# A change to a kernel

A Trainium2 kernel in raw Bass. Each change is traced through the code before it is run; then its result is given, and at the end why.

## The inputs

From the reference program:

~~~python
D_MODEL = 1024
BATCH = 1
SEQ = 1024
DEPTH = 1
BRANCH_WIDTH = D_MODEL // 2
N_BRANCHES = 4
CHUNK = 64
CONV_WIDTH = 4
NORM_EPS = 1e-6
HGRN_HEADS = 4
HGRN_EXPAND = BRANCH_WIDTH // HGRN_HEADS
HGRN_FDIM = HGRN_HEADS * HGRN_EXPAND
HGRN_VDIM = BRANCH_WIDTH
HGRN_VHEAD = HGRN_VDIM // HGRN_HEADS
SSD_DINNER = BRANCH_WIDTH
SSD_HEADDIM = 64
SSD_HEADS = SSD_DINNER // SSD_HEADDIM
SSD_GROUPS = 2
SSD_HPG = SSD_HEADS // SSD_GROUPS
SSD_STATE = 64
SSD_CONV_DIM = SSD_DINNER + 2 * SSD_GROUPS * SSD_STATE
GLA_HEADS = 4
GLA_KDIM = BRANCH_WIDTH // 2
GLA_VDIM = BRANCH_WIDTH
GLA_HEAD_K = GLA_KDIM // GLA_HEADS
GLA_HEAD_V = GLA_VDIM // GLA_HEADS
GLA_GATE_RANK = 16
GLA_GATE_NORMALIZER = 16.0
LRU_WIDTH = BRANCH_WIDTH
LRU_BLOCKS = 8
LRU_BLOCK = LRU_WIDTH // LRU_BLOCKS
LRU_C = 8.0
D_FF = ((8 * D_MODEL // 3 + 255) // 256) * 256
D_IN = sum(IN_SPLITS)
F32 = jnp.float32
_first_inputs = first_inputs
_narrow_inputs = first_inputs
DEPTH_2 = 2
D_HEAD = 64
GRID_W = 64
def setup_inputs(seed=0):
    out = dict(first_inputs(seed))
    for name, value in second_inputs(seed + 1).items():
        if name != "x":
            out[name + "_2"] = value
    return out
def setup_inputs(seed=0):
    import zlib
    import numpy as np
    out = dict(_drawn_inputs(seed))
    spreads = {}
    factors = {'gla_gate_b': 3.336,
     'lru_ba': 8.0,
     'lru_bx': 5.877,
     'norm_e_2': 3.571,
     'gq_a_2': 8.0,
     'gk_a_2': 8.0,
     'rpb_a_2': 4.7,
     'gq_b_2': 8.0,
     'gk_b_2': 8.0,
     'g_cq_2': 8.0,
     'g_ckv_2': 7.996,
     'gq_c_2': 8.0,
     'gk_c_2': 8.0,
     'gq_d_2': 21.64,
     'lam_q1_2': 16.159,
     'lam_k1_2': 34.712,
     'lam_k2_2': 42.564,
     'gk_d_2': 8.0,
     'g_sub_d_2': 8.0}
    for name, (base, spread) in spreads.items():
        noise = np.random.default_rng([zlib.crc32(name.encode()), seed]).standard_normal(out[name].shape)
        drawn = base * np.exp(spread * noise) if base else spread * noise
        out[name] = __import__('jax').numpy.asarray(drawn.astype(out[name].dtype))
    for name, factor in factors.items():
        out[name] = (out[name] * factor).astype(out[name].dtype)
    return out
~~~

## The kernel

This version passes the check below. Parts that the changes do not touch are left out, as marked.

~~~python
from contextlib import ExitStack
import itertools
import math
import numpy as np
import concourse.bass as bass
from concourse import mybir
F32 = mybir.dt.float32
F32R = mybir.dt.float32r
I32 = mybir.dt.int32
ALU = mybir.AluOpType
ACT = mybir.ActivationFunctionType
AX = mybir.AxisListType
P = 128
D = 1024
L = 1024
# ... lines 16 to 30 left out
PC = {}
# ... lines 32 to 37 left out
    PC[_name] = _at
    _at += _n
NPAR = _at
# ... lines 41 to 47 left out
def build(nc, a):
    with ExitStack() as ctx:
# ... lines 50 to 54 left out
        H = sb("H", [P, KD, L])
# ... lines 56 to 63 left out
        WR = sb("WR", [P, 4, 8, P])
# ... lines 65 to 68 left out
        PAR = sb("PAR", [P, NPAR])
        SM = sb("SM", [P, 40])
        PS = [ctx.enter_context(nc.psum_tensor(f"ps{i}", [P, L], F32)) for i in range(4)]
        def sem(name):
            return ctx.enter_context(nc.semaphore(name))
        s_cst_in = sem("cst_in")
        s_dve_step = sem("dve_step")
        s_act_step = sem("act_step")
# ... lines 77 to 127 left out
        s_qnewton = sem("qnewton")
        s_kdup = sem("kdup")
        s_hidhi = sem("hidhi")
        s_hidlo = sem("hidlo")
        s_part = sem("part")
# ... lines 133 to 138 stand in the diff
        s_negmax = sem("negmax")
        s_pexp = sem("pexp")
        s_probs = sem("probs")
        s_qbd = sem("qbd")
        s_kz = sem("kz")
# ... lines 144 to 150 left out
        freed = [ctx.enter_context(nc.semaphore(f"freed{i}")) for i in range(4)]
        w_in = [ctx.enter_context(nc.semaphore(f"w_in{i}")) for i in range(4)]
        def A(i):
            return AR[:, i, :]
        def R(i):
            return ARR[i // 4][:, i % 4, :]
        def par(name, j=0, p=P):
            c = PC[name] + j
            return PAR[0:p, c:c + 1]
        def cm(name, p=P, q=P):
            return CST[0:p, CM[name]:CM[name] + q]
        IDENT = cm("ident")
# ... lines 163 to 175 left out
        nw = [0]
        nsplit = [0]
        def bank(name):
            return J[name] % 4
        def turn(name):
# ... lines 181 to 186 stand in the diff
        PROB = {"B": [A(i) for i in (16, 17, 18, 19)], "C": [A(16), A(17), A(24), MSKF]}
        XLEV = [21, 22, 28]
        LX_RAW, LXC, LX_GATE = [17, 24], [23, 25], [16, 26]
        FILL = {1: {0: [("g", 0)], 2: [("v", 0)], 4: [("vt", 0)]},
                2: {-1: [("g", 0)], 0: [("g", 1)], 1: [("v", 0)], 2: [("vt", 0), ("v", 1)], 4: [("vt", 1)]}}
# ... lines 192 to 215 left out
        def _(pe):
# ... lines 217 to 222 left out
            def weight(src, n, m=P, kp=P, nk=8, dup=False):
                w = nw[0]
                nw[0] += 1
                loads.append((src, n, m, kp, nk, dup))
                return w
            def gemm(name, src, rhs, m=P, kp=P, nk=8, dup=False):
                pt, n = opn(name)
                pe.wait_ge(freed[n % 4], n // 4)
                w = weight(src, n, m, kp, nk, dup)
# ... lines 232 to 237 left out
            def three(pt, slot, m, norm):
                for h in range(2):
                    first = norm is not None and h == 0
# ... lines 241 to 299 left out
            def spread(name, roots, heads=1):
                spreads[0] += 1
                pe.wait_ge(s_newton, spreads[0])
                pt, n = opn(name)
                pe.wait_ge(freed[n % 4], n // 4)
                for t in (0, 4, 1, 5, 2, 6, 3, 7):
                    g, i = t // 4, t % 4
                    rows = slice(g * 64, g * 64 + 64)
                    m = P // heads
                    for h in range(heads):
                        row = CST[rows, CE + 2 * i + h:CE + 2 * i + h + 1].to_broadcast([64, m])
                        mm = pe.matmul(pt[h * m:h * m + m, t * P:t * P + P], row, roots[rows, 256:384], start=True, stop=True)
                mm.then_inc(filled[n % 4], 1)
# ... lines 313 to 533 left out
            def run(name, iters, jobs, first=None, norm=None, ready={}):
# ... lines 535 to 554 left out
                with pe.Fori(0, iters) as i:
                    w, ns = w0, ns0
                    for k, (ws, rhs) in enumerate(jobs):
# ... lines 558 to 569 left out
                        for src, nk in ws:
                            if k in ready:
                                pe.wait_ge(s_ys, ready[k])
# ... lines 573 to 621 left out
            def rope(name, mat, x, m=P):
                pe.wait_ge(freed[bank(name)], turn(name))
                pt, n = opn(("rope", cnt["rope"]))
                cnt["rope"] += 1
                pe.wait_ge(freed[n % 4], n // 4)
                for h in range(2):
                    mm = pe.matmul(pt[0:m, h * 512:h * 512 + 512], mat, x[0:m, h * 512:h * 512 + 512],
                                   start=True, stop=True)
                mm.then_inc(filled[n % 4], 1)
            def hn(name, kind, srcs, m=P):
# ... lines 632 to 634 left out
            def hb(heads=1):
                spread(("hb", cnt["hn"] - 1), A(23), heads)
                return ("hb", cnt["hn"] - 1)
# ... lines 638 to 646 left out
            def prep_a(p):
                xgemm(("qa", p), cols(wie, EQA + p * P), norm=3 if p == 0 else None)
                yield
                hn(("qa", p), "w64", [A(22)])
                xgemm(("ka", p), cols(wie, EKA + p * P))
                yield
                hb(2)
                xgemm(("va", p), cols(wie, EVA + p * P))
                yield
                hn(("ka", p), "w64", [A(22)])
# ... lines 657 to 659 left out
                hb(2)
                xgemm(("ga", p), cols(wie, EG + p * P))
                yield
            def prep_bkv():
                xgemm(("kb",), cols(wie, EKB))
                xgemm(("vb",), cols(wie, EVB))
                hn(("kb",), "w64", [A(22)])
                pe.wait_ge(freed[bank(("vb",))], turn(("vb",)))
                transposes(("vbt",), A(27))
                rope(hb(2), cm("pB"), A(10))
                yield
            def prep_b(p):
                xgemm(("qb", p), cols(wie, EQB + p * P))
                yield
                rope(("qb", p), cm("pB"), A(8 + p % 2))
# ... lines 675 to 677 left out
            def prep_c0():
# ... lines 679 to 682 left out
                hn(("cq", 1), "w256", [A(22), A(24)])
                xgemm(("kpe",), cols(wio, OKPE, 32), m=32)
                hb()
                hn(("ckv",), "w128", [A(16)])
                last = hb()
                pe.wait_ge(freed[bank(last)], turn(last))
                yield
            def prep_c(h):
                p = h // 2
                if h % 2:
                    pe.wait_ge(freed[bank(("vc", p))], turn(("vc", p)))
# ... lines 694 to 700 stand in the diff
                gemm(("kc", h), cols(wckv, h * 128, 64, nk=1), rhs=lambda k: A(28), m=64, nk=1)
                yield
# ... lines 703 to 726 stand in the diff
                transposes(("vdt", h), A(27))
                yield
                xgemm(("gd", h), cols(wio, OG + 512 + h * P))
                yield
            def attend_windows(ready):
                nu = 32
                base = cnt["unit"]
                for s in range(nu + LAG + 1):
                    if s < nu:
                        p, u = s // 8, s % 8
                        if u == 0:
                            ready(p)
# ... lines 739 to 775 left out
            def att_a():
                def ready(p):
                    pe.wait_ge(s_qbd, p + 1)
                    pe.wait_ge(s_vs_in, 32 * (p + 1))
                return attend_windows(ready)
            def attend_pairs(kind, q, k, v, ready):
# ... lines 782 to 784 left out
                for s in range(nu + 2):
                    if s < nu:
                        b, p, u = base + s, s // 8, s % 8
                        if u == 0:
                            ready(p)
                        rows = slice(u * P, u * P + P)
                        if kind == "B":
# ... lines 792 to 794 left out
                            for h in range(2):
                                for m, (pt, n) in enumerate(two):
                                    e = slice(m * 64, m * 64 + 64)
                                    mm = pe.matmul(pt[:, h * 512:h * 512 + 512], q(p, m)[e, rows],
# ... lines 799 to 801 left out
                        else:
                            for m in range(2):
                                pt, n = opn(("S", b, m))
                                pe.wait_ge(freed[n % 4], n // 4)
                                for h in range(2):
                                    mm = pe.matmul(pt[:, h * 512:h * 512 + 512], q(p, m)[0:96, rows],
# ... lines 808 to 833 left out
            def att_b():
                def ready(p):
                    pe.wait_ge(s_kdup, 3)
                    pe.wait_ge(s_rope_tmp, 1 + p + 1)
                return attend_pairs("B", lambda p, m: A(8 + p % 2), lambda p, m: A(10 + p // 2),
# ... lines 839 to 845 stand in the diff
            def att_d():
                base = BASE["D"] = cnt["unit"]
                first = cnt["prob"]
                nu = 32
                for s in range(nu + LAG + 5):
# ... lines 851 to 857 stand in the diff
                            pe.wait_ge(freed[n % 4], n // 4)
                        for g in range(2):
                            for m, (pt, n) in enumerate(two):
                                e = slice(m * 64, m * 64 + 64)
                                mm = pe.matmul(pt[:, g * 512:g * 512 + 512], A(8 + h % 2)[e, u * P:u * P + P],
# ... lines 863 to 888 left out
                    if s >= 8 and s % 8 == POST + 1:
                        spread(("odb", s // 8 - 1), A(23))
# ... lines 891 to 898 left out
            def heads_out(name, w, at):
                def ready(i, k):
# ... lines 901 to 904 left out
                for f in range(KD):
                    split_gemm((name, f), cols(w, f * P), KD, lambda k: XH[:, k, :], lambda k: R(k),
                               ready if f == 0 else None)
# ... lines 908 to 913 left out
            mm = pe.matmul(pt[:, 0:2], cm("one", 64), SM[0:64, 30:32], start=True, stop=True)
# ... lines 915 to 931 left out
        def _(sp):
            sp.dma_start(CST[:, :], a["cst"]).then_inc(s_cst_in, 16)
            sp.dma_start(PAR[:, :], a["par"]).then_inc(s_cst_in, 16)
# ... lines 935 to 938 left out
            def load(w, src, m, kp, nk, dup):
                dst = WR[:, w % 4]
                if len(src.shape) == 2:
                    dst = dst[0:kp, 0, 0:m]
                elif src.shape[1] == 2 and src.shape[2] == 64:
                    dst = dst[:, 0, :].rearrange("p (h c) -> p h c", h=2)
                elif dup:
                    dst = dst.rearrange("p k (two c) -> p k two c", two=2)[:, 0:nk, 0, :]
                    sp.dma_start(dst, src).then_inc(s_half_in, 16)
                    dst = WR[:, w % 4].rearrange("p k (two c) -> p k two c", two=2)[:, 0:nk, 1, :]
                    sp.wait_ge(s_half_in, 16 * (dups[0] + 1))
                    dups[0] += 1
                else:
                    dst = dst[:, 0:nk, 0:m]
                sp.dma_start(dst, src).then_inc(w_in[w % 4], 16)
            dups = [0]
            w = 0
            for e in loads:
                if e[0] == "run":
                    _, iters, nj, body = e
                    nb = len(body)
                    def issue(i, kk, prev):
                        src, _, nk = body[kk]
# ... lines 962 to 991 left out
                else:
                    src, n, m, kp, nk, dup = e
# ... lines 994 to 1000 left out
        def _(act):
            done = {}
            def tick(sem):
                done[sem.name] = done.get(sem.name, 0) + 1
                return done[sem.name]
# ... lines 1006 to 1014 left out
            def seeds(name, x):
                logs()
                act.wait_ge(filled[bank(name)], turn(name))
                act.activation(x[:, 0:P], PS[bank(name)][:, 0:P], ACT.Ln, bias=epsc).then_inc(s_act_step, 1)
                act.wait_ge(s_act_step, tick(s_act_step))
                act.activation(x[:, 0:P], x[:, 0:P], ACT.Exp, scale=-0.5).then_inc(s_seed, 1)
# ... lines 1021 to 1028 left out
            def rms(i):
                seeds(("norm", i), A(25))
                if i != 2:
                    for k in range(KD):
                        act.wait_ge(s_normed, i * KD + k + 1)
                        act.activation(XH[:, k, :], A(26 + k % 3), ACT.Copy).then_inc(s_xhi, 1)
# ... lines 1035 to 1054 left out
            act.activation(SM[0:8, 0:1], par("alog", 0, 8), ACT.Exp).then_inc(s_nega, 1)
# ... lines 1056 to 1076 left out
            act.activation(A(1)[0:8, :], A(0)[0:8, :], ACT.Abs).then_inc(s_act_step, 1)
            act.wait_ge(s_act_step, tick(s_act_step))
            act.activation(A(1)[0:8, :], A(1)[0:8, :], ACT.Exp, scale=-1.0).then_inc(s_act_step, 1)
            act.wait_ge(s_act_step, tick(s_act_step))
# ... lines 1081 to 1138 left out
            act.activation(SM[:, 4:8], PAR[:, PC["lam"]:PC["lam"] + 4], ACT.Abs).then_inc(s_act_step, 1)
            act.wait_ge(s_act_step, tick(s_act_step))
            act.activation(SM[:, 4:8], SM[:, 4:8], ACT.Exp, scale=-1.0).then_inc(s_lsp_in, 1)
# ... lines 1142 to 1163 left out
            def gla_q(u):
                act.wait_ge(filled[bank(("q", u))], turn(("q", u)))
                act.activation(A(16), PS[bank(("q", u))][:, :], other(ACT.Silu) if u < 4 else ACT.Copy,
                               scale=1.0 if u < 4 else 0.125).then_inc(freed[bank(("q", u))], 1)
                act.wait_ge(freed[bank(("q", u))], turn(("q", u)))
            def gla_k(u):
                act.wait_ge(filled[bank(("k", u))], turn(("k", u)))
                t = PS[bank(("k", u))]
                if u < 4:
                    act.activation(A(17), t[:, :], other(ACT.Sigmoid), scale=-1.0).then_inc(s_act_step, 1)
                    act.wait_ge(s_act_step, tick(s_act_step))
# ... lines 1175 to 1183 left out
            for u in range(6):
# ... lines 1185 to 1195 left out
                act.activation(A(19), A(18), ACT.Abs).then_inc(s_act_step, 1)
                act.wait_ge(s_act_step, tick(s_act_step))
                act.activation(A(19), A(19), ACT.Exp, scale=-1.0).then_inc(s_act_step, 1)
                act.wait_ge(s_act_step, tick(s_act_step))
# ... lines 1200 to 1204 left out
                for l in range(NLEV):
# ... lines 1206 to 1210 left out
                    for kind, hh in FILL[nh].get(l - 2, ()):
# ... lines 1212 to 1214 left out
                        dst = {"g": [A(26), A(14)], "v": [A(24), A(24)], "vt": [A(25), A(13)]}[kind][hh]
# ... lines 1216 to 1232 left out
                for hh in range(nh):
# ... lines 1234 to 1237 left out
                    act.activation(A(24), t[:, :], ACT.Copy).then_inc(s_act_step, 1)
                    act.wait_ge(s_act_step, tick(s_act_step))
# ... lines 1240 to 1252 left out
            for k in range(4):
# ... lines 1254 to 1263 left out
                act.activation(A(19), PS[bank(("li", k))][:, :], other(ACT.Sigmoid), bias=par("bx", k))\
# ... lines 1265 to 1267 left out
                act.activation(A(21), A(18), other(ACT.Tanh), scale=SM[:, 8 + k:9 + k]).then_inc(s_lru_q, 1)
                act.wait_ge(s_lru_q, tick(s_lru_q))
                act.activation(A(18), A(18), ACT.Exp, scale=SM[:, 12 + k:13 + k]).then_inc(s_lru_q, 1)
                act.wait_ge(s_lru_q, tick(s_lru_q))
                act.wait_ge(s_lru_b, k + 1)
                act.activation(A(21), A(21), other(ACT.Sqrt), scale=2.0).then_inc(s_lru_q, 1)
# ... lines 1274 to 1279 left out
            for b in range(4):
                for k in range(4):
# ... lines 1282 to 1285 left out
                    act.activation(R(16 + 4 * (b % 2) + k), A(4 * b + k), ACT.Copy).then_inc(s_yhi, 1)
                    act.wait_ge(s_yhi, tick(s_yhi))
            for i in range(KD):
                act.wait_ge(s_acc, 2 * KD + i + 1)
                act.activation(R(i), ACC[:, i, :], ACT.Copy).then_inc(s_mhi, 1)
# ... lines 1291 to 1294 left out
            def hidden_high(t, k):
                nu = J[("ffn_in", t // 8)] + 2 * k + 1
                act.wait_ge(freed[nu % 4], nu // 4 + 1)
                act.activation(R(k), A(26 + t % 2), ACT.Copy).then_inc(s_hidhi, 1)
# ... lines 1299 to 1312 left out
            norm_after("ffn_out", 2)
            for k in range(KD):
                act.wait_ge(s_normed, 2 * KD + k + 1)
                square(3, k)
            rms(3)
# ... lines 1318 to 1328 stand in the diff
            def root(name=None):
                act.wait_ge(s_newton, done[s_seed.name])
                if name is None:
                    name = ("hn", cnt["hn"])
                    cnt["hn"] += 1
                seeds(name, A(23))
            def qroot():
# ... lines 1336 to 1342 left out
                act.activation(y, PS[bank(name)][:, 0:16], ACT.Ln, bias=epsc).then_inc(s_act_step, 1)
                act.wait_ge(s_act_step, tick(s_act_step))
                act.activation(y, y, ACT.Exp, scale=-0.5).then_inc(s_qseed, 1)
                act.wait_ge(s_qseed, tick(s_qseed))
            def to_sbuf(name):
                act.wait_ge(filled[bank(name)], turn(name))
                act.activation(A(27), PS[bank(name)][:, :], ACT.Copy).then_inc(freed[bank(name)], 1)
                act.wait_ge(freed[bank(name)], turn(name))
            def to_tokens(name, dst):
                act.wait_ge(filled[bank(name)], turn(name))
                act.activation(dst, PS[bank(name)][:, :], ACT.Copy).then_inc(freed[bank(name)], 1)
                act.wait_ge(freed[bank(name)], turn(name))
            def prep_a(p):
# ... lines 1356 to 1358 left out
                raw(("qa", p), A(8 + p % 2), A(22))
                yield
                root()
                raw(("ka", p), A(10 + p % 2), A(22))
# ... lines 1363 to 1379 left out
            def tables(which):
                act.dma_start(A(25), a["rope"][2 * which]).then_inc(s_tab_in, 16)
                act.dma_start(A(26), a["rope"][2 * which + 1]).then_inc(s_tab_in, 16)
            def gate(name, dst):
                act.wait_ge(filled[bank(name)], turn(name))
                act.activation(dst, PS[bank(name)][:, :], other(ACT.Silu)).then_inc(freed[bank(name)], 1)
                act.wait_ge(freed[bank(name)], turn(name))
                logs()
            def prep_bkv():
                act.wait_ge(s_od_done, 32)
                tables(0)
                raw(("kb",), A(10), A(22))
# ... lines 1392 to 1394 left out
                act.wait_ge(s_rope_tmp, 1)
                for dst, src in ((A(11)[0:64], A(10)[64:128]), (A(11)[64:128], A(10)[64:128]),
                                 (A(10)[64:128], A(10)[0:64])):
                    act.activation(dst, src, ACT.Copy).then_inc(s_kdup, 1)
                    act.wait_ge(s_kdup, tick(s_kdup))
                yield
            def prep_b(p):
                raw(("qb", p), A(8 + p % 2), A(22), gain=par("gqb"))
# ... lines 1403 to 1409 left out
            def prep_c0():
                tables(1)
                for j in range(2):
                    act.wait_ge(filled[bank(("cq", j))], turn(("cq", j)))
                    t = PS[bank(("cq", j))]
                    act.activation(A(18 + j), t[:, :], ACT.Copy).then_inc(s_act_step, 1)
                    act.wait_ge(s_act_step, tick(s_act_step))
                    act.activation(A(22 + 2 * j), t[:, :], ACT.Square)\
                        .then_inc(freed[bank(("cq", j))], 1)
                    act.wait_ge(freed[bank(("cq", j))], turn(("cq", j)))
                raw(("ckv",), A(28), A(16))
# ... lines 1421 to 1435 stand in the diff
                    if p >= 2:
                        last = ("O", BASE["C"] + 8 * (p - 2) + 7)
                        act.wait_ge(freed[bank(last)], turn(last))
                    gate(("gc", p), A(14 + p % 2))
# ... lines 1440 to 1451 stand in the diff
                yield
# ... lines 1453 to 1474 stand in the diff
                yield
                if h >= 2:
                    act.wait_ge(s_od_done, 32 + h - 1)
                gate(("gd", h), A(14 + h % 2))
                yield
            def attend(kind, nu, scale):
                base = cnt["unit"]
                nm = 2 if kind == "D" else 1
                for s in range(nu + LAG + 1 + (4 if kind == "D" else 0)):
                    if s < nu:
                        b = base + s
                        for m in range(nm):
# ... lines 1487 to 1492 left out
                            if kind == "A":
                                for rr in range(2):
                                    act.activation(pr[:, rr * 512:rr * 512 + 512], pr[:, rr * 512:rr * 512 + 512], ACT.Exp,
                                         bias=SM[:, 20 + 2 * (b % 2) + rr:21 + 2 * (b % 2) + rr],
                                         accum_out=SM[:, 24 + 2 * (b % 2) + rr:25 + 2 * (b % 2) + rr]).then_inc((s_pexp if rr else s_act_step), 1)
                                    act.wait_ge((s_pexp if rr else s_act_step), tick((s_pexp if rr else s_act_step)))
                            else:
                                act.activation(pr, PS[J[("S", b, m)] % 4][:, :], ACT.Exp,
                                     scale=RS[s // 8 % 2][:, 2 * (s % 8) + m:2 * (s % 8) + m + 1],
# ... lines 1502 to 1504 left out
                    if LAG <= s < nu + LAG:
# ... lines 1506 to 1509 left out
                        act.activation(A(20 + b % 2), PS[bank(("T", b))][:, :], ACT.Copy)\
# ... lines 1511 to 1516 left out
            def attend_pairs(kind, scale):
                base = cnt["unit"]
                nu = 32
                for s in range(nu + 2):
                    if s < nu:
                        b = base + s
                        for m in range(2):
# ... lines 1524 to 1528 left out
                            act.activation(PROB[kind][i], PS[bank(("S", b, m))][:, :], ACT.Exp, scale=row_scale(kind, s, m),
# ... lines 1530 to 1562 left out
            def high(k, last):
                act.wait_ge(freed[bank(last)], turn(last))
                act.activation(XH[:, k, :], A(k), ACT.Copy).then_inc(s_ehi, 1)
# ... lines 1566 to 1605 left out
        def _(v):
            done = {}
            def tick(sem):
                done[sem.name] = done.get(sem.name, 0) + 1
                return done[sem.name]
            def TT(o, x, y, op):
                return v.tensor_tensor(o, x, y, op)
# ... lines 1613 to 1618 left out
            def add_square(i, k):
                v.wait_ge(s_nsq, i * KD + k + 1)
                TT(A(28), A(28), A(26 + k % 2), ALU.add).then_inc(s_sumsq, 1)
                v.wait_ge(s_sumsq, tick(s_sumsq))
            def newton(name, x):
# ... lines 1624 to 1626 left out
                STT(z, PS[bank(name)][:, 0:P], EPS, y, ALU.add, ALU.mult).then_inc(freed[bank(name)], 1)
# ... lines 1628 to 1630 left out
                STT(x[:, 2 * P:3 * P], z, 1.5, y, ALU.add, ALU.mult).then_inc(s_newton, 1)
                v.wait_ge(s_newton, tick(s_newton))
            def spread(name):
                v.wait_ge(filled[bank(name)], turn(name))
                return PS[bank(name)]
# ... lines 1636 to 1639 left out
            def norm(i, w, then=None):
# ... lines 1641 to 1648 left out
                for k in range(KD):
                    if then is None and k >= 3 and k % 2:
                        v.wait_ge(s_xlo[0], norm_turn(i) * (KD // 2) + (k - 3) // 2 + 1)
                    dst = H[:, k, :] if then is not None else A(26 + k % 3)
                    STT(dst, H[:, k, :], par(w, k), rb[:, :], ALU.mult, ALU.mult).then_inc(s_normed, 1)
# ... lines 1654 to 1663 left out
            def residual_norm(name, i):
                for k in range(KD):
# ... lines 1666 to 1668 left out
                    TT(H[:, k, :], H[:, k, :], PS[n % 4][:, :], ALU.add).then_inc(freed[n % 4], 1)
# ... lines 1670 to 1673 left out
            def conv(src, dst, w, nf, fi, b):
                TS(dst, src, par(w, 3 * nf + fi), par(b, fi), ALU.mult, ALU.add).then_inc(s_dve_step, 1)
                v.wait_ge(s_dve_step, tick(s_dve_step))
                for s in (1, 2, 3):
                    STT(dst[:, s:L], src[:, 0:L - s], par(w, (3 - s) * nf + fi), dst[:, s:L], ALU.mult, ALU.add).then_inc((s_conv if s == 3 else s_dve_step), 1)
# ... lines 1679 to 1689 left out
            STT(A(0)[0:8, :], A(0)[0:8, :], 0.0, A(1)[0:8, :], ALU.max, ALU.add).then_inc(s_dve_step, 1)
# ... lines 1691 to 1730 left out
            for j in range(4):
                v.wait_ge(filled[bank(("sU", j))], turn(("sU", j)))
                t = PS[bank(("sU", j))]
                for i in range(2 if j < 3 else 1):
# ... lines 1735 to 1744 left out
                    TT(sst[:, c + 1, :], sst[:, c + 1, :], t[:, i * 512:i * 512 + 512], ALU.add).then_inc(s_ssd_state, 1)
# ... lines 1746 to 1750 left out
            def ssd_head(h):
# ... lines 1752 to 1758 left out
                TT(tt(A(25)), tt(A(25)), neg, ALU.add).then_inc(s_segm, 1)
# ... lines 1760 to 1768 left out
            for k in range(4):
# ... lines 1770 to 1778 left out
                if k % 2:
# ... lines 1780 to 1784 left out
                    for j in (k - 1, k):
                        STT(A(4 + j), A(8 + j), par("snw", j), rb[:, :], ALU.mult, ALU.mult).then_inc(s_ys, 1)
# ... lines 1787 to 1790 left out
            TS(z, e, 2.0, None, ALU.add).then_inc(s_dve_step, 1)
# ... lines 1792 to 1798 left out
            TS(acc, z2, 2.0 / 13, 2.0 / 11, ALU.mult, ALU.add).then_inc(s_dve_step, 1)
            v.wait_ge(s_dve_step, tick(s_dve_step))
            for o in (9, 7, 5, 3, 1):
                TT(acc, acc, z2, ALU.mult).then_inc(s_dve_step, 1)
                v.wait_ge(s_dve_step, tick(s_dve_step))
                TS(acc, acc, 2.0 / o, None, ALU.add).then_inc(s_dve_step, 1)
# ... lines 1805 to 1807 left out
            TS(e, PAR[:, PC["lam"]:PC["lam"] + 4], -1.0, 0.0, ALU.mult, ALU.max).then_inc(s_dve_step, 1)
            v.wait_ge(s_dve_step, tick(s_dve_step))
            TT(acc, acc, e, ALU.add).then_inc(s_dve_step, 1)
# ... lines 1811 to 1817 left out
            for u in range(6):
# ... lines 1819 to 1828 left out
                for t in range(NT):
                    c = slice(t * P, t * P + P)
                    v.tensor_tensor_scan(A(20)[:, c], CST[:, CONE:CONE + 1].to_broadcast([P, P]), A(18)[:, c],
                                            0.0, ALU.mult, ALU.add).then_inc(s_dve_step, 1)
# ... lines 1833 to 1884 left out
                for c in range(1, NT - 1):
                    el = A(18)[:, c * P + P - 1:c * P + P]
                    STT(s[:, (c + 1) * P:(c + 2) * P], s[:, c * P:c * P + P], el, t[:, c * P:c * P + P],
                           ALU.mult, ALU.add).then_inc((s_g_state if c == NT - 2 else s_dve_step), 1)
# ... lines 1889 to 1892 left out
                for hh in range(nh):
# ... lines 1894 to 1898 left out
                    dst = A(u) if u < 4 else A(8 + 2 * (u - 4) + hh)
                    if u == 5 and hh == 0:
                        v.wait_ge(gate_out[GU[4] % 2], 16 * (GU[4] // 2 + 1))
                    TT(dst, A(24), [A(26), A(14)][hh], ALU.mult).then_inc(s_ys, 1)
# ... lines 1903 to 1907 left out
            for k in range(4):
# ... lines 1909 to 1911 left out
                TS(A(22), A(21), 1.0, None, ALU.add).then_inc(s_dve_step, 1)
# ... lines 1913 to 1922 left out
                v.tensor_tensor_scan(A(22), A(18), A(21), 0.0, ALU.mult, ALU.add).then_inc(s_dve_step, 1)
# ... lines 1924 to 1938 left out
            for b in range(4):
                for i in range(KD):
# ... lines 1941 to 1946 left out
                    if b:
                        TT(ACC[:, i, :], ACC[:, i, :], A(28), ALU.add).then_inc(s_acc, 1)
# ... lines 1949 to 1960 left out
            for g, (t0, nt) in enumerate(GROUPS):
# ... lines 1962 to 1971 left out
                if g == 2:
                    for f in range(KD):
                        v.wait_ge(h_in[f], 32)
                        TT(H[:, f, :], H[:, f, :], A(16 + f), ALU.add).then_inc(s_part, 1)
                        v.wait_ge(s_part, tick(s_part))
                for f in range(KD if g < 2 else 0):
                    n = J[("ffn_out", g, f)]
                    v.wait_ge(filled[n % 4], n // 4 + 1)
                    if g:
                        TT(A(16 + f), A(16 + f), PS[n % 4][:, :], ALU.add).then_inc(freed[n % 4], 1)
# ... lines 1982 to 1987 left out
            cnt = {"hn": 0, "hq": 0, "unit": 0, "rope": 0}
            TT(SM[0:64, 30:31], PAR[0:64, PC["lq1"]:PC["lq1"] + 1], PAR[0:64, PC["lk1"]:PC["lk1"] + 1], ALU.mult).then_inc(s_dve_step, 1)
            v.wait_ge(s_dve_step, tick(s_dve_step))
            TT(SM[0:64, 31:32], PAR[0:64, PC["lq2"]:PC["lq2"] + 1], PAR[0:64, PC["lk2"]:PC["lk2"] + 1], ALU.mult).then_inc(s_lam_e, 1)
            v.wait_ge(s_lam_e, tick(s_lam_e))
            def hn():
                newton(("hn", cnt["hn"]), A(23))
                cnt["hn"] += 1
            def hb(x, g, m=P):
                name = ("hb", cnt["hn"] - 1)
                STT(x[0:m, :], x[0:m, :], g[0:m], spread(name)[0:m, :], ALU.mult, ALU.mult).then_inc(freed[bank(name)], 1)
                v.wait_ge(freed[bank(name)], turn(name))
            def hq(rs, scale):
# ... lines 2001 to 2004 left out
                STT(z, PS[bank(name)][:, 0:16], EPS, y, ALU.add, ALU.mult).then_inc(freed[bank(name)], 1)
# ... lines 2006 to 2008 left out
                STT(z, z, 1.5, y, ALU.add, ALU.mult).then_inc(s_qnewton, 1)
                v.wait_ge(s_qnewton, tick(s_qnewton))
                TS(rs, z, scale).then_inc(s_dve_step, 1)
                v.wait_ge(s_dve_step, tick(s_dve_step))
            def rope(x, m=P):
                i = cnt["rope"]
                cnt["rope"] += 1
                v.wait_ge(filled[bank(("rope", i))], turn(("rope", i)))
                t = PS[bank(("rope", i))]
                TT(A(27)[0:m, :], t[0:m, :], A(26)[0:m, :], ALU.mult)\
                    .then_inc(freed[bank(("rope", i))], 1)
                v.wait_ge(freed[bank(("rope", i))], turn(("rope", i)))
                TT(x[0:m, :], x[0:m, :], A(25)[0:m, :], ALU.mult).then_inc(s_dve_step, 1)
                v.wait_ge(s_dve_step, tick(s_dve_step))
                TT(x[0:m, :], x[0:m, :], A(27)[0:m, :], ALU.add).then_inc(s_rope_tmp, 1)
                v.wait_ge(s_rope_tmp, tick(s_rope_tmp))
            def prep_a(p):
# ... lines 2026 to 2028 left out
                TT(b, b, m, ALU.add).then_inc(s_dve_step, 1)
                v.wait_ge(s_dve_step, tick(s_dve_step))
                yield
                hn()
                yield
                hb(A(8 + p % 2), par("gqa"))
                yield
                hn()
# ... lines 2037 to 2042 stand in the diff
                v.wait_ge(s_tab_in, 32)
                rope(A(10))
                yield
            def prep_b(p):
                yield
                rope(A(8 + p % 2))
                hq(RS[p % 2], 0.125)
                yield
            def prep_c0():
                hn()
                name = ("hb", cnt["hn"] - 1)
                STT(A(18), A(18), par("gcq", 0), spread(name)[:, :], ALU.mult, ALU.mult).then_inc(s_dve_step, 1)
                v.wait_ge(s_dve_step, tick(s_dve_step))
                hb(A(19), par("gcq", 1))
# ... lines 2057 to 2085 stand in the diff
                nm = 2 if kind == "D" else 1
                for s in range(nu + LAG + 1 + (4 if kind == "D" else 0)):
                    if s < nu:
                        b = base + s
                        if kind == "A" and s % 8 == 0:
# ... lines 2091 to 2097 left out
                        for m in range(nm):
                            v.wait_ge(filled[bank(("S", b, m))], turn(("S", b, m)))
                            t = PS[bank(("S", b, m))]
                            if kind == "A":
# ... lines 2102 to 2104 left out
                                for rr in range(2):
                                    r = 2 * (b % 8) + rr
                                    off = min(max(r - 4, 0), 8) - r + 7
                                    step = STT(A(16 + b % 2)[:, rr * 512:rr * 512 + 512], t[:, rr * 512:rr * 512 + 512],
                                           0.125, A(25 + p % 2)[:, off * 64:off * 64 + 512], ALU.mult, ALU.add)
# ... lines 2110 to 2125 left out
                    if LAG + 1 <= s < nu + LAG + 1:
# ... lines 2127 to 2131 left out
                        q = slice((u % 8) * P, (u % 8) * P + P)
# ... lines 2133 to 2136 left out
                        else:
                            gname, g = gate(u)
                            v.wait_ge(freed[bank(gname)], turn(gname))
                            if kind == "A":
                                for hh in range(2):
                                    e = slice(hh * 64, hh * 64 + 64)
# ... lines 2143 to 2154 left out
                    if s < nu:
# ... lines 2156 to 2173 left out
                        elif kind == "D":
# ... lines 2175 to 2178 left out
                            STT(pr, A(17 + (b % 2) * nm), rc[:, 1:2], pr, ALU.mult, ALU.add).then_inc(s_probs, 1)
# ... lines 2180 to 2264 left out
            TS(SM[:, 29:30], SM[:, 29:30], -LAM_INIT, None, ALU.add).then_inc(s_dve_step, 1)
            v.wait_ge(s_dve_step, tick(s_dve_step))
            TS(SM[:, 28:29], par("gsub"), 1.0 - LAM_INIT).then_inc(s_dve_step, 1)
# ... lines 2268 to 2274 left out
            for k in range(KD):
# ... lines 2276 to 2278 left out
                TT(H[:, k, :], H[:, k, :], PS[n % 4][:, :], ALU.add).then_inc(freed[n % 4], 1)
# ... lines 2280 to 2283 left out
            def tick(sem):
                done[sem.name] = done.get(sem.name, 0) + 1
                return done[sem.name]
# ... lines 2287 to 2306 left out
def constants():
# ... lines 2308 to 2338 left out
    rope = np.zeros((6, P, L), np.float32)
# ... lines 2340 to 2342 left out
        for d0, half, ang in starts:
# ... lines 2344 to 2356 left out
def pack(x):
    par = np.zeros((P, NPAR), np.float32)
# ... lines 2359 to 2395 left out
def kernel(**inputs):
# ... lines 2397 to 2409 left out
    cst, msk, rope = constants()
# ... lines 2411 to 2423 left out
~~~

## The check

Each version is built for the chip and then run in the instruction-level simulator with its race detector on. The run must end, and the outputs must be finite and agree with the reference within bounds. A version can fail by a data race, a semaphore race, a deadlock, NaN or inf, wrong values, a read of memory that it has not written, or a refusal by the build. The simulator fills memory that was never written with NaN and refuses most reads of bytes that still belong to an earlier tile. The race detector takes semaphore waits and drains, with what follows from them, as order. Queue order serves between TensorE's matmuls and transposes, except in the row-tile case below; on another engine it does not order a compute instruction's write after an earlier compute instruction's read, whatever the distance. It also counts as data races, when nothing orders them, two engines on one PSUM bank and 32-partition quadrant, reads included; two matmuls from different row tiles of one tiling mode into one bank and quadrant; and two Pool instructions in which different Q7 cores both read or both write the same 16 partitions, the cores being counted from each operand's start partition. A wait on an engine's compute instruction covers its earlier compute instructions. Most reads of SBUF or PSUM bytes last written under another tensor's name are refused, padding included.

## Change 1, to the kernel above

~~~diff
--- before.py
+++ after.py
@@ -133,6 +133,7 @@
         s_ehi = sem("ehi")
         s_elo = sem("elo")
         s_rope_tmp = sem("rope_tmp")
+        s_rot_in = sem("rot_in")
         s_tab_in = sem("tab_in")
         s_vs_in = sem("vs_in")
         s_bias_in = sem("bias_in")
@@ -181,6 +182,8 @@
             return J[name] // 4 + 1
         GU = {}
         BASE = {}
+        CREADY = []
+        DREADY = []
         GROUPS = [(0, 8), (8, 8), (16, 6)]
         RS = [A(23)[:, 544 + 16 * j:560 + 16 * j] for j in range(4)]
         CQ, CK = [8, 9, 4, 5], [10, 11, 6, 7]
@@ -694,7 +697,6 @@
                     transposes(("vct", p), A(27))
                 gemm(("qc", h), cols(wcq, h * 96, 96, nk=2), rhs=lambda k: A(18 + k), m=96, nk=2)
                 yield
-                rope(("qc", h), cm("pC", 96, 96), A(CQ[h % 4]), 96)
                 hq(("qc", h), "w96", 96)
                 if h % 2 == 0:
                     xgemm(("gc", p), cols(wio, OG + p * P))
@@ -703,24 +705,21 @@
                 pe.wait_ge(s_kraw, h + 1)
                 hn(("kc", h), "w96", [A(22)], 96)
                 yield
-                ready = hb()
+                CREADY.append(hb())
                 if h % 2 == 0:
                     src = wckv.rearrange("k (h c) -> k h c", c=128)[:, 2 * p:2 * p + 2, 64:128]
                     gemm(("vc", p), src, rhs=lambda k: A(28), nk=1)
-                rope(ready, cm("pC", 96, 96), A(CK[h % 4]), 96)
                 yield
             def prep_d(h):
                 xgemm(("qd", h), cols(wio, OQD + h * P))
                 yield
-                rope(("qd", h), cm("pD"), A(8 + h % 2))
                 hq(("qd", h), "w64")
                 xgemm(("kd", h), cols(wio, OKD + h * P))
                 yield
                 hn(("kd", h), "w64", [A(22)])
                 yield
-                ready = hb(2)
-                yield
-                rope(ready, cm("pD"), A(10 + h % 2))
+                DREADY.append(hb(2))
+                yield
                 xgemm(("vd", h), cols(wio, OVD + h * P))
                 yield
                 pe.wait_ge(freed[bank(("vd", h))], turn(("vd", h)))
@@ -839,7 +838,9 @@
                                     lambda p, c, m: A(12)[:, c * P + p // 2 * 64:c * P + p // 2 * 64 + 64], ready)
             def att_c():
                 def ready(p):
-                    pe.wait_ge(s_rope_tmp, 5 + 4 * p + 4)
+                    pe.wait_ge(s_rope_tmp, 6 + 2 * p + 2)
+                    for name in CREADY[2 * p:2 * p + 2]:
+                        pe.wait_ge(freed[bank(name)], turn(name))
                     pe.wait_ge(freed[bank(("vct", p))], turn(("vct", p)))
                 return attend_pairs("C", lambda p, m: A(CQ[2 * (p % 2) + m]), lambda p, m: A(CK[2 * (p % 2) + m]),
                                     lambda p, c, m: A(12 + p % 2)[:, c * P + m * 64:c * P + m * 64 + 64], ready)
@@ -851,7 +852,8 @@
                     if s < nu:
                         b, h, u = base + s, s // 8, s % 8
                         if u == 0:
-                            pe.wait_ge(s_rope_tmp, 21 + 2 * h + 2)
+                            pe.wait_ge(s_rope_tmp, 14 + 2 * h + 2)
+                            pe.wait_ge(freed[bank(DREADY[h])], turn(DREADY[h]))
                             pe.wait_ge(freed[bank(("vdt", h))], turn(("vdt", h)))
                         two = [opn(("S", b, m)) for m in range(2)]
                         for pt, n in two:
@@ -1318,11 +1320,18 @@
             act.wait_ge(s_xlo[0], 3 * KD // 2)
             act.wait_ge(s_xlo[1], 3 * KD // 2)
             cnt = {"hn": 0, "hq": 0, "unit": 0, "s": 0, "vs": 0}
-            def raw(name, dst, sq, m=P, gain=1.0):
+            def rotated(dst, src, starts, half):
+                for r in starts:
+                    act.dma_start(dst[r:r + half, :], src[r + half:r + 2 * half, :]).then_inc(s_rot_in, 16)
+                    act.dma_start(dst[r + half:r + 2 * half, :], src[r:r + half, :]).then_inc(s_rot_in, 16)
+            def raw(name, dst, sq, m=P, gain=1.0, turned=None):
                 act.wait_ge(filled[bank(name)], turn(name))
                 t = PS[bank(name)]
                 act.activation(dst[0:m, :], t[0:m, :], ACT.Copy, scale=gain).then_inc(s_act_step, 1)
                 act.wait_ge(s_act_step, tick(s_act_step))
+                if turned is not None:
+                    tmp, starts, half = turned
+                    rotated(tmp, dst, starts, half)
                 act.activation(sq[0:m, :], t[0:m, :], ACT.Square)\
                     .then_inc(freed[bank(name)], 1)
                 act.wait_ge(freed[bank(name)], turn(name))
@@ -1421,15 +1430,26 @@
                 root()
                 act.wait_ge(filled[bank(("kpe",))], turn(("kpe",)))
                 act.activation(A(8)[96:128, :], PS[bank(("kpe",))][0:32, :], ACT.Copy)\
+                    .then_inc(s_act_step, 1)
+                act.wait_ge(s_act_step, tick(s_act_step))
+                act.activation(A(21)[64:96, :], PS[bank(("kpe",))][0:32, :], ACT.Copy)\
                     .then_inc(freed[bank(("kpe",))], 1)
                 act.wait_ge(freed[bank(("kpe",))], turn(("kpe",)))
+                c = PC["gkc"]
+                act.activation(A(21)[64:96, :], A(21)[64:96, :], ACT.Copy, scale=PAR[64:96, c:c + 1]).then_inc(s_act_step, 1)
+                act.wait_ge(s_act_step, tick(s_act_step))
+                rotated(A(27), A(21), (64,), 16)
                 root()
+                act.wait_ge(s_rope_tmp, 6)
+                act.activation(A(9)[96:128, :], A(21)[64:96, :], ACT.Copy).then_inc(s_act_step, 1)
+                act.wait_ge(s_act_step, tick(s_act_step))
                 yield
             def prep_c(h):
                 p = h // 2
                 if h % 2:
                     to_tokens(("vct", p), A(12 + p % 2))
-                raw(("qc", h), A(CQ[h % 4]), A(22), 96, par("gqc", 0, 96))
+                act.wait_ge(s_rope_tmp, 6 + h)
+                raw(("qc", h), A(CQ[h % 4]), A(22), 96, par("gqc", 0, 96), (A(27), (64,), 16))
                 yield
                 qroot()
                 if h % 2 == 0:
@@ -1440,12 +1460,12 @@
                 act.wait_ge(filled[bank(("kc", h))], turn(("kc", h)))
                 t = PS[bank(("kc", h))]
                 kt = A(CK[h % 4])
-                act.activation(kt[0:64, :], t[0:64, :], ACT.Copy).then_inc(s_act_step, 1)
+                act.activation(kt[0:64, :], t[0:64, :], ACT.Copy, scale=par("gkc", 0, 64)).then_inc(s_act_step, 1)
                 act.wait_ge(s_act_step, tick(s_act_step))
                 act.activation(A(22)[0:64, :], t[0:64, :], ACT.Square)\
                     .then_inc(freed[bank(("kc", h))], 1)
                 act.wait_ge(freed[bank(("kc", h))], turn(("kc", h)))
-                act.activation(kt[64:96, :], A(8)[96:128, :], ACT.Copy).then_inc(s_act_step, 1)
+                act.activation(kt[64:96, :], A(9)[96:128, :], ACT.Copy).then_inc(s_act_step, 1)
                 act.wait_ge(s_act_step, tick(s_act_step))
                 act.activation(A(22)[64:96, :], A(8)[96:128, :], ACT.Square).then_inc(s_kraw, 1)
                 act.wait_ge(s_kraw, tick(s_kraw))
@@ -1453,22 +1473,23 @@
                 root()
                 yield
                 if h % 2 == 0:
-                    act.wait_ge(s_rope_tmp, 5 + 2 * h + 2)
+                    act.wait_ge(s_rope_tmp, 6 + h + 1)
                     to_sbuf(("vc", p))
                 yield
             def prep_d(h):
                 if h == 0:
-                    act.wait_ge(s_rope_tmp, 5 + 16)
+                    act.wait_ge(s_rope_tmp, 6 + 8)
                     tables(2)
-                raw(("qd", h), A(8 + h % 2), A(22), gain=par("gqd"))
+                act.wait_ge(s_rope_tmp, 14 + 2 * h)
+                raw(("qd", h), A(8 + h % 2), A(22), gain=par("gqd"), turned=(A(27), (0, 64), 8))
                 yield
                 qroot()
-                raw(("kd", h), A(10 + h % 2), A(22))
+                raw(("kd", h), A(10 + h % 2), A(22), gain=par("gkd"), turned=(A(28), (0, 64), 8))
                 yield
                 root()
                 yield
                 yield
-                act.wait_ge(s_rope_tmp, 21 + 2 * h + 2)
+                act.wait_ge(s_rope_tmp, 14 + 2 * h + 1)
                 to_sbuf(("vd", h))
                 yield
                 to_tokens(("vdt", h), A(12 + h % 2))
@@ -2037,6 +2058,20 @@
                 yield
                 hb(A(10 + p % 2), par("gka"))
                 yield
+            turns = [0]
+            def rotate(x, tmp, ndma, rows=slice(0, P)):
+                turns[0] += 16 * ndma
+                v.wait_ge(s_rot_in, turns[0])
+                TT(tmp[rows, :], tmp[rows, :], A(26)[rows, :], ALU.mult).then_inc(s_dve_step, 1)
+                v.wait_ge(s_dve_step, tick(s_dve_step))
+                TT(x[rows, :], x[rows, :], A(25)[rows, :], ALU.mult).then_inc(s_dve_step, 1)
+                v.wait_ge(s_dve_step, tick(s_dve_step))
+                TT(x[rows, :], x[rows, :], tmp[rows, :], ALU.add).then_inc(s_rope_tmp, 1)
+                v.wait_ge(s_rope_tmp, tick(s_rope_tmp))
+            def kb(x, m=P):
+                name = ("hb", cnt["hn"] - 1)
+                TT(x[0:m, :], x[0:m, :], spread(name)[0:m, :], ALU.mult).then_inc(freed[bank(name)], 1)
+                v.wait_ge(freed[bank(name)], turn(name))
             def prep_bkv():
                 hn()
                 hb(A(10), par("gkb"))
@@ -2057,29 +2092,29 @@
                 hn()
                 hb(A(28), par("gckv"))
                 v.wait_ge(s_tab_in, 64)
+                rotate(A(21), A(27), 2, slice(64, 96))
                 yield
             def prep_c(h):
                 yield
-                rope(A(CQ[h % 4]), 96)
                 hq(RS[h % 4], 96 ** -0.5)
+                rotate(A(CQ[h % 4]), A(27), 2, slice(64, 96))
                 yield
                 hn()
                 yield
-                hb(A(CK[h % 4]), par("gkc"), 96)
-                rope(A(CK[h % 4]), 96)
+                kb(A(CK[h % 4]), 96)
                 yield
             def prep_d(h):
                 yield
                 if h == 0:
                     v.wait_ge(s_tab_in, 96)
-                rope(A(8 + h % 2))
                 hq(RS[h % 2], 0.125)
-                yield
+                rotate(A(8 + h % 2), A(27), 4)
+                yield
+                rotate(A(10 + h % 2), A(28), 4)
                 hn()
                 yield
-                hb(A(10 + h % 2), par("gkd"))
-                yield
-                rope(A(10 + h % 2))
+                kb(A(10 + h % 2))
+                yield
                 yield
             def attend(kind, nu, scale, odst, gate, nv, o0):
                 base = cnt["unit"]
~~~

### Trace

1. The diff in order.
- It adds semaphore `s_rot_in` and the Python lists `CREADY`, `DREADY`.
- PE drops the `rope` matmuls of prep_c and prep_d. `att_c` and `att_d` wait on new `s_rope_tmp` counts and on `freed` of the recorded hb banks.
- ACT gains `rotated`, a set of partition-moving SBUF DMAs, and `raw` may call it.
- prep_c0 puts kpe into A(21)[64:96], scales it, rotates it through A(27), and copies it to A(9)[96:128].
- ACT prep_c and prep_d get gains, new waits, and temporaries A(27) and A(28).
- DVE gains `rotate` and `kb`. prep_c0, prep_c and prep_d use them.

2. `s_rope_tmp` counts. prep_bkv contributes 1 and four prep_b calls contribute 4, giving 5. prep_c0's `rotate` gives 6. Eight prep_c calls give one each: after h=0 it is 7, after h=3 it is 10, after h=7 it is 14. prep_d gives two per head: 16 after h=0, 22 after h=3. `att_c` asks 8 for p=0 and 14 for p=3. `att_d` asks 16 for h=0 and 22 for h=3. All the new constants agree.

3. Key readiness. In prep_c the K tile's last writer is now `kb`, whose `freed` is that of the hb bank. `CREADY[2 * p:2 * p + 2]` holds heads 2p and 2p+1, and PE waits for each. In prep_d, `kb` follows both rotates, and `DREADY[h]` is waited. Query tiles are covered by the rope counts. This closes.

4. kpe arithmetic. Is rotating before the norm the same? The root is one factor per token, and the gain is applied to A(21) before its rotation and to kt[0:64] in its copy. The squares still use raw PSUM and raw A(8)[96:128]. The factor then comes through `kb`. Values agree, and A(9)[96:128] lies outside the 96 rows of CQ[1].

5. Legality. The ACT outputs start at partitions 64 and 96 and the PSUM input at 0. A scalar at PAR[64:96] matches the output's partitions. In prep_c0 and prep_c, DVE `rotate` uses rows 64:96 in all operands, all in one quadrant. DMAs touch SBUF only, with one partition step in dim 0. Nothing is refused.

6. Temporary contents in prep_d. With starts 0 and 64 and half 8, the DMAs write rows 0:16 and 64:80, while DVE multiplies all 128 rows. Other rows of A(27) and A(28) hold earlier values, written under AR. They vanish if the sine table is zero there. The table's filling lines are left out, but `half` 8 suggests partial rotation.

7. DMA semaphore in prep_c0. Two DMAs raise `s_rot_in` to 32, and `rotate(A(21), A(27), 2, ...)` waits for 32. ACT then waits `s_rope_tmp >= 6` before reading A(21) and before any later rotation. That wait follows DVE's DMA wait. Only one group is in flight.

8. prep_c. Each `raw(("qc", h), ...)` is preceded by `act.wait_ge(s_rope_tmp, 6 + h)`. At h=0 the earlier rotate is complete; DVE then waits 64. At h=3 ACT waits 9, so head 2's wait for 128 has passed; head 3 waits 160. At h=7 ACT waits 13 and DVE waits 288. Successive groups are separated. A(27) is later used by `to_sbuf(("vc", p))`, which waits 6+h+1, and `to_tokens` for its transpose precedes the next DMA. This closes.

9. prep_d, buffers. qd's DMAs write A(27) after ACT waits 14+2h, covering both rotates of the earlier head. vd's copy to A(27) waits 14+2h+1, after this head's q rotate. kd's A(28) is free of the previous head's rotate through the 14+2h wait. ckv reading ended with prep_c. Buffer ordering on the printed lines is good.

10. prep_d, semaphore. Can increments from kd's DMAs stand in for qd's? At h=0 `s_rot_in` is 288. ACT `raw(("qd", h), ...)` issues four DMAs that would bring it to 352. After the yield ACT runs `qroot()` and then `raw(("kd", h), ...)`, which issues four more on the same semaphore, up to 416. Between the groups ACT waits for the q statistics and for `filled` of kd. No wait on `s_rot_in` and no wait for `s_rope_tmp` 15 is there.

11. On DVE, `hq(RS[h % 2], 0.125)` comes first and then `rotate(A(8 + h % 2), A(27), 4)` with `v.wait_ge(s_rot_in, 352)`. Does PE's kd projection depend on that rotate? PE issues `hq(("qd", h), "w64")` and `xgemm(("kd", h), ...)` with no rope wait between. The hq statistics are freed by DVE before the rotate. Neither path carries DVE's passage of 352 to ACT. The left-out lines of `qroot` concern the statistics and come before DVE's rotate; they could not wait for it by the printed calls.

12. So ACT may issue kd's four DMAs while DVE has not passed 352. The Trainium skill's DMA page says that completion is not FIFO per issuing engine, and that two DMAs in flight on one semaphore can let a wait pass before the earlier data has landed. With eight in flight, 64 increments toward 352 may mix q and k completions. The wait at 352 can thus be met by different increments, and DVE's read of A(27) is not ordered after all q writes. At h=1 the same happens at 480, and at h=3 at 736. The second wait, 416 at h=0, is sound because it needs all eight.

13. Is an actual delay enough to close this? Attention work lies between the two groups, so the q DMAs will usually have landed. That is timing, not order; the kd increments stay unordered with DVE's wait.

14. Deadlock check. DVE reaches each rotate without needing the later ACT wait that it releases. In prep_c0 the ckv statistics come before both `rotate` and ACT's wait for 6. No cycle appears. The earlier life of A(21) from attention rests partly on left-out lines, and nothing printed shows a conflict.

15. Weighing: arithmetic, counts and buffers close. The remaining fault is the shared `s_rot_in` between q and k groups of prep_d, present on every head. A semaphore race is forecast; the data race on A(27) is its consequence.

Verdict before the run: it fails with a semaphore race (chance of passing: 12 in 100).

### Result

The version failed with a semaphore race.

~~~text
SemaphoreRace: Activation (I-21806) increments semaphore 173:rot_in from 352 to 368 and is not ordered after DVE (I-27480)'s wait for it >= 352, which can be met by Activation (I-21776) (incremented it to 304), Activation (I-21777) (incremented it to 320), Activation (I-21778) (incremented it to 336), Activation (I-21779) (incremented it to 352) and also by Activation (I-21777) (incremented it to 320), Activation (I-21778) (incremented it to 336), Activation (I-21779) (incremented it to 352) and this update: on hardware the wait may pass after either.
~~~

## Trying a fix

Steps 10 to 12 already found this. At h=0, DVE's wait for `s_rot_in` >= 352 should count the four q DMAs, I-21776 to I-21779. ACT's I-21806, the first kd DMA, raises 352 to 368 with no order after that wait. Giving kd its own count adds no cross-engine wait.

~~~diff
--- before.py
+++ after.py
@@ -135,4 +135,5 @@
         s_rope_tmp = sem("rope_tmp")
         s_rot_in = sem("rot_in")
+        s_rotk_in = sem("rotk_in")
         s_tab_in = sem("tab_in")
         s_vs_in = sem("vs_in")
@@ -1321,8 +1322,8 @@
             act.wait_ge(s_xlo[1], 3 * KD // 2)
             cnt = {"hn": 0, "hq": 0, "unit": 0, "s": 0, "vs": 0}
-            def rotated(dst, src, starts, half):
+            def rotated(dst, src, starts, half, dma=s_rot_in):
                 for r in starts:
-                    act.dma_start(dst[r:r + half, :], src[r + half:r + 2 * half, :]).then_inc(s_rot_in, 16)
-                    act.dma_start(dst[r + half:r + 2 * half, :], src[r:r + half, :]).then_inc(s_rot_in, 16)
+                    act.dma_start(dst[r:r + half, :], src[r + half:r + 2 * half, :]).then_inc(dma, 16)
+                    act.dma_start(dst[r + half:r + 2 * half, :], src[r:r + half, :]).then_inc(dma, 16)
             def raw(name, dst, sq, m=P, gain=1.0, turned=None):
                 act.wait_ge(filled[bank(name)], turn(name))
@@ -1331,6 +1332,6 @@
                 act.wait_ge(s_act_step, tick(s_act_step))
                 if turned is not None:
-                    tmp, starts, half = turned
-                    rotated(tmp, dst, starts, half)
+                    tmp, starts, half, *rest = turned
+                    rotated(tmp, dst, starts, half, *rest)
                 act.activation(sq[0:m, :], t[0:m, :], ACT.Square)\
                     .then_inc(freed[bank(name)], 1)
@@ -1485,5 +1486,5 @@
                 yield
                 qroot()
-                raw(("kd", h), A(10 + h % 2), A(22), gain=par("gkd"), turned=(A(28), (0, 64), 8))
+                raw(("kd", h), A(10 + h % 2), A(22), gain=par("gkd"), turned=(A(28), (0, 64), 8, s_rotk_in))
                 yield
                 root()
@@ -2059,8 +2060,8 @@
                 hb(A(10 + p % 2), par("gka"))
                 yield
-            turns = [0]
-            def rotate(x, tmp, ndma, rows=slice(0, P)):
-                turns[0] += 16 * ndma
-                v.wait_ge(s_rot_in, turns[0])
+            turns = {}
+            def rotate(x, tmp, ndma, rows=slice(0, P), dma=s_rot_in):
+                turns[dma.name] = turns.get(dma.name, 0) + 16 * ndma
+                v.wait_ge(dma, turns[dma.name])
                 TT(tmp[rows, :], tmp[rows, :], A(26)[rows, :], ALU.mult).then_inc(s_dve_step, 1)
                 v.wait_ge(s_dve_step, tick(s_dve_step))
@@ -2111,5 +2112,5 @@
                 rotate(A(8 + h % 2), A(27), 4)
                 yield
-                rotate(A(10 + h % 2), A(28), 4)
+                rotate(A(10 + h % 2), A(28), 4, dma=s_rotk_in)
                 hn()
                 yield
~~~

The q waits become 352, 416, 480 and 544 on `s_rot_in`; the k waits become 64, 128, 192 and 256 on `s_rotk_in`. ACT's wait for `s_rope_tmp` at 14+2h separates each head's groups from the previous ones on both. No new wait can close a cycle. One more semaphore is used, and left-out lines may reveal another user of A(28) or nonzero sine rows; these are the main risks. Chance of passing: 77 in 100.

The patched version passed the check.

The check passed; the patched version was not run on a chip. The patch cures the fault: kd's DMAs can no longer raise the count that the q rotate waits on. It costs one more semaphore and gives up no overlap and no part of the change. `act.wait_ge(s_rope_tmp, 14 + 2 * h + 1)` before the kd `raw` is another place to mend, at the price of ACT waiting for DVE's q rotate; no run tried it.

## Why change 1 failed

The rule, for a wait that counts DMA increments, as here: an increment that the wait did not count is safe only when it is ordered after the wait or after the increments that the wait counted. The message shows an increment ordered after neither. The Trainium skill's DMA page warns of the same case and wants one semaphore per in-flight slot.

Before the change these lines had no rotation DMAs: PE's `rope` wrote a PSUM bank, guarded by its `filled` and `freed` counts. On a chip DVE could multiply stale rows of A(27).

The trace in hindsight. The forecast before the first run was right. Step 10 decided it by asking whether kd's increments could stand in for qd's; steps 11 and 12 closed the ways out, and all three hold. The 416 after both groups and the later q waits, 480 for h=1 and 736 for h=3, are not in the message but follow from the code. Step 6 rested on left-out table lines, step 11 partly on the left-out body of `qroot`, and step 13 rightly refused to take likely timing for order. The result settles step 11's doubt: ACT has no order after DVE's wait. The passing check leaves no failure from step 6's stale rows or step 14's life of A(21). The data race on A(27) that step 15 names as a consequence is not reported for the patched version, where q and k no longer share a count.

To carry over. When a change puts a second group of DMAs on a semaphore that a consumer already waits on, check that the second group's increments are ordered after that wait, or after the increments that the wait counts. Separate buffers, and a correct final count, do not supply that order.
